# A change to a kernel

A Trainium2 kernel in Tile. Each change is traced through the code before it is run; then its result is given, and at the end why.

## The inputs

From the reference program:

~~~python
D_MODEL = 2048
BATCH = 1
SEQ = 512
DEPTH = 1
SGU_WIDTH = D_MODEL // 2
SGU_CHUNK = 128
SGU_GROUPS = 8
SGU_GROUP_DIM = SGU_WIDTH // SGU_GROUPS
HY_WIDTH = D_MODEL // 2
HY_ORDER = 2
HY_SHORT = 3
HY_EMB = 33
HY_BANDS = (HY_EMB - 1) // 2
HY_FILTER_HIDDEN = 64
HY_DIRS = 2
HY_DECAY_TARGET = 1e-2
HY_FAST_DECAY = 0.3
HY_SLOW_DECAY = 1.5
HY_FILTER_INIT_SCALE = 0.05
N_BRANCHES = 2
D_FF = 4 * D_MODEL
IN_WIDTH = 2 * SGU_WIDTH + (HY_ORDER + 1) * HY_WIDTH + N_BRANCHES * D_MODEL
N_MOD = 6
DEEPNORM_ALPHA = (2.0 * DEPTH) ** 0.25
DEEPNORM_BETA = (8.0 * DEPTH) ** -0.25
LN_EPS = 1e-5
kernel_name = "hybrid_gmlp_hyena_deepnorm_adaln_block"
~~~

The reference program's inputs, by name, type and shape:

~~~text
x: float32 [1, 512, 2048]
c: float32 [1, 2048]
w_ada: float32 [1, 2048, 12288]
b_ada: float32 [1, 12288]
w_in: float32 [1, 2048, 9216]
b_in: float32 [1, 9216]
sgu_ln_g: float32 [1, 1024]
sgu_ln_b: float32 [1, 1024]
sgu_w: float32 [1, 8, 128, 128]
sgu_b: float32 [1, 8, 128]
hy_conv_w: float32 [1, 3, 3072]
hy_conv_b: float32 [1, 3072]
hy_w1: float32 [1, 33, 64]
hy_b1: float32 [1, 64]
hy_w2: float32 [1, 64, 64]
hy_b2: float32 [1, 64]
hy_freq: float32 [1, 64]
hy_w3: float32 [1, 64, 4096]
hy_skip: float32 [1, 2, 1024]
w_branch_a: float32 [1, 1024, 2048]
w_branch_b: float32 [1, 1024, 2048]
w_o: float32 [1, 2048, 2048]
b_o: float32 [1, 2048]
ln1_g: float32 [1, 2048]
ln1_b: float32 [1, 2048]
w_m1: float32 [1, 2048, 8192]
b_m1: float32 [1, 8192]
w_m2: float32 [1, 8192, 2048]
b_m2: float32 [1, 2048]
ln2_g: float32 [1, 2048]
ln2_b: float32 [1, 2048]
~~~

## The kernel

This version passes the check below.

~~~python
import math
from contextlib import ExitStack
import numpy as np
import concourse.bass as bass
import concourse.tile as tile
from concourse import mybir
from concourse._compat import with_exitstack
from concourse.masks import make_identity
F32 = mybir.dt.float32
F32R = mybir.dt.float32r
AF = mybir.ActivationFunctionType
OP = mybir.AluOpType
PSUM = bass.MemoryType.PSUM
DRAM = bass.MemoryType.DRAM
P = 128
D = 2048
L = 512
KC = D // P
W = 1024
FF = 8192
SLAB = 8
NSLAB = FF // (SLAB * P)
HID = 64
EMB = 33
LN_EPS = 1e-5
ALPHA = 2.0 ** 0.25
N2 = 2 * L
TWO_PI = 2.0 * math.pi
C1 = 6.28125
C2 = float(np.float32(np.round((TWO_PI - C1) * 2.0 ** 21) / 2.0 ** 21))
C3 = float(np.float32(TWO_PI - C1 - C2))
MAGIC = 1.5 * 2.0 ** 23
@with_exitstack
def block_kernel(ctx: ExitStack, tc: tile.TileContext, t):
    nc = tc.nc
    const = ctx.enter_context(tc.tile_pool(name="const", bufs=1))
    heap = ctx.enter_context(tc.tile_pool(name="heap", bufs=39))
    actp = ctx.enter_context(tc.tile_pool(name="actp", bufs=KC))
    wts = ctx.enter_context(tc.tile_pool(name="wts", bufs=3))
    small = ctx.enter_context(tc.tile_pool(name="small", bufs=2))
    dram = ctx.enter_context(tc.tile_pool(name="dram", bufs=1, space=DRAM))
    psum = ctx.enter_context(tc.tile_pool(name="psum", bufs=8, space=PSUM))
    ALL = slice(0, L)
    HALVES = slice(0, L // 2), slice(L // 2, L)
    def slot(name, dt=F32):
        return heap.tile([P, 512], dt, name=name, tag="slot")
    def slot_pair(name):
        return slot(name + "h", F32R), slot(name + "l", F32R)
    def act_pair(kc):
        both = actp.tile([P, 1024], F32R, name=f"act{kc}", tag="act")
        return both[:, 0:512], both[:, 512:1024]
    def bank(name):
        return psum.tile([P, 512], F32, name=name, tag="bank")
    def f32(ap):
        return ap.bitcast(F32)
    def load(dst, src):
        nc.sync.dma_start(dst, src)
        return dst
    def split(src, hi, lo):
        nc.scalar.copy(hi, src)
        nc.vector.tensor_tensor(lo, src, f32(hi), op=OP.subtract)
    def blocks():
        w_in, w_o, w1, w2 = t["w_in"], t["w_o"], t["w_m1"], t["w_m2"]
        for kp in range(8):
            for cg in (4, 5):
                yield w_in, cg, kp
        def groups():
            for cg in (6, 7, 8, 9, 14):
                yield w_in, cg
            for cg in range(4):
                if cg < 3:
                    yield w_in, 15 + cg
                yield t["w_b"], cg
            for cg in (2, 3, 10, 0, 1):
                yield w_in, cg
            for cg in range(4):
                yield t["w_a"], cg
                if cg < 3:
                    yield w_in, 11 + cg
            for cg in (0, 1, 2, 3, 2, 3):
                yield w_o, cg
            for s in range(NSLAB):
                n = SLAB // 4
                for cg in range(n) if s else (0, 1, 0, 1):
                    yield w1, s * n + cg
                for cg in (0, 1, 2, 3) if s < NSLAB - 1 else (0, 1, 2, 3, 2, 3):
                    yield w2, s * 4 + cg
        for w, cg in groups():
            for kp in range(w.shape[1]):
                yield w, cg, kp
    class Weights:
        def __init__(self):
            self.blocks = blocks()
            self.raw, self.ready, self.ahead, self.done = [], [], 1, False
        def load(self):
            w, cg, kp = next(self.blocks, (None, 0, 0))
            if w is None:
                self.done = True
                return
            raw = wts.tile([P, 1024], F32, name="wraw", tag="wraw")
            load(raw, w[cg, kp])
            self.raw.append((raw, (w.name, cg, kp)))
        def prepare(self):
            while self.raw and len(self.ready) <= self.ahead:
                raw, what = self.raw.pop(0)
                hi = wts.tile([P, 1024], F32R, name="whi", tag="whi")
                lo = wts.tile([P, 1024], F32R, name="wlo", tag="wlo")
                split(raw, hi, lo)
                self.ready.append((hi, lo, what))
                self.load()
        def take(self, w, cg, kp):
            self.prepare()
            hi, lo, what = self.ready.pop(0)
            assert what == (w.name, cg, kp), (what, w.name, cg, kp)
            return hi, lo
    weights = Weights()
    background = []
    def dense_steps(out, w, cg, pairs, act, tok=ALL, by_token=False, stages=None, tail=False):
        n = tok.stop - tok.start
        full = [bank(f"d{i}") for i in range(4)]
        out.extend(b[:, :n] for b in full)
        def products(i, kp, hi, lo):
            for j in range(2):
                kc = 2 * kp + j
                ah, al = act[kc]
                first, last = kc == 0, kc == 2 * pairs - 1
                if by_token:
                    s = slice(i * P, (i + 1) * P)
                    c = slice(512 * j, 512 * (j + 1))
                    terms = (ah[:, s], hi[:, c]), (ah[:, s], lo[:, c]), (al[:, s], hi[:, c])
                else:
                    s = slice(512 * j + i * P, 512 * j + (i + 1) * P)
                    terms = (hi[:, s], ah[:, tok]), (hi[:, s], al[:, tok]), (lo[:, s], ah[:, tok])
                for m, (a, b) in enumerate(terms):
                    nc.tensor.matmul(out[i], a, b, start=first and m == 0, stop=last and m == 2)
                if not tail or kp < pairs - 2:
                    yield
        kept = []
        for kp in range(pairs):
            hi, lo = weights.take(w, cg, kp)
            if tail and kp >= pairs - 2:
                kept.append((kp, hi, lo))
                if len(kept) == 2:
                    for i in range(4):
                        for k_ in kept:
                            for _ in products(i, *k_):
                                pass
                        for f in (stages or {}).get("tail", ()) if i == 1 else ():
                            f()
            else:
                live = [products(i, kp, hi, lo) for i in range(4)]
                for _ in range(2):
                    for g in live:
                        next(g)
            for f in (stages or {}).get(kp, ()):
                f()
            if background:
                background.pop(0)()
            yield
    def dense(*args, **kw):
        out = []
        for _ in dense_steps(out, *args, **kw):
            pass
        return out
    def rstd_of(var):
        ve, sd, y, q, r = (small.tile(list(var.shape), F32, name=f"rs{k}", tag=f"rs{k}") for k in range(5))
        nc.vector.tensor_scalar(ve, var, 0.0, LN_EPS, op0=OP.max, op1=OP.add)
        nc.scalar.activation(sd, ve, AF.Sqrt)
        nc.vector.reciprocal(y, sd)
        nc.vector.tensor_mul(q, y, y)
        nc.vector.tensor_mul(q, q, ve)
        nc.vector.tensor_scalar(q, q, -0.5, 1.5, op0=OP.mult, op1=OP.add)
        nc.vector.tensor_mul(r, y, q)
        return r
    def cload(name, shape):
        return load(const.tile(list(shape), F32, name="c_" + name), t[name])
    hw1 = cload("hw1", (EMB, HID))
    featT = load(slot("featT")[:EMB], t["featT"])
    hcol = cload("hcol", (HID, 3))
    hw2 = cload("hw2", (HID, HID))
    bada = cload("bada", (P, 6, KC))
    cond = const.tile([P, D], F32, name="cond")
    for h in range(4):
        c_ = slice(512 * h, 512 * (h + 1))
        load(cond[:, c_], t["c"][:, c_].broadcast_to([P, 512]))
    ident = const.tile([P, P], F32, name="ident")
    make_identity(nc, ident)
    inv_d = const.tile([P, 1], F32, name="inv_d")
    nc.vector.memset(inv_d, 1.0 / D)
    mean4 = const.tile([P, P], F32, name="mean4")
    nc.vector.memset(mean4, 1.0 / 512.0)
    dots = const.tile([P, 6, KC, 2], F32, name="dots")
    mod = const.tile([P, 6, KC], F32, name="mod")
    class Modulation:
        def __init__(self, order, room=lambda: 0):
            self.order, self.raw, self.room = [(m, kc, h) for m, kc in order for h in range(2)], [], room
        def load(self):
            early = sum(r[0] for r in self.raw)
            more = early < min(self.room(), 8)
            if self.order and (more or len(self.raw) - early < 3):
                m, kc, h = self.order.pop(0)
                if more:
                    raw = actp.tile([P, 1024], F32, name="araw", tag="act")
                else:
                    raw = wts.tile([P, 1024], F32, name="araw", tag="araw")
                load(raw, t["ada"][m, kc, h])
                self.raw.append((more, raw, m, kc, h))
        def step(self):
            _, raw, m, kc, h = self.raw.pop(0)
            nc.vector.scalar_tensor_tensor(raw, raw, 1.0, cond[:, 1024 * h:1024 * (h + 1)], op0=OP.mult,
                                           op1=OP.mult, accum_out=dots[:, m, kc, h:h + 1])
            if len(self.raw) < 8:
                self.load()
    def mod_sum(m, kc):
        nc.vector.tensor_tensor(mod[:, m, kc], dots[:, m, kc, 0], dots[:, m, kc, 1], op=OP.add)
        nc.vector.tensor_tensor(mod[:, m, kc], mod[:, m, kc], bada[:, m, kc], op=OP.add)
    spec = dram.tile([2, 2, 4, 2, P, 512], F32, name="spec")
    hfb = const.tile([HID, 2], F32, name="hfb")
    nc.vector.tensor_scalar(hfb, hcol[:, 0:2], hcol[:, 2:3], None, op0=OP.mult)
    class Sine:
        def __init__(self, w, x, hid, out):
            self.out = out[:HID]
            ps = bank("flt")
            nc.tensor.matmul(ps[:HID], w, x, start=True, stop=True)
            nc.scalar.activation(self.out, ps[:HID], AF.Identity, bias=hfb[:, hid:hid + 1], scale=hcol[:, 2:3])
        def finish(self):
            s, k = self.out, slot("sine_k")[:HID]
            nc.vector.tensor_scalar(k, s, 1.0 / TWO_PI, MAGIC, op0=OP.mult, op1=OP.add)
            nc.vector.tensor_scalar(k, k, -MAGIC, None, op0=OP.add)
            for c in (C1, C2, C3):
                nc.vector.scalar_tensor_tensor(s, k, -c, s, op0=OP.mult, op1=OP.add)
            nc.vector.tensor_scalar(s, s, math.pi, -math.pi, op0=OP.min, op1=OP.max)
            nc.scalar.activation(s, s, AF.Sin)
            return s
    def table(name, tiles):
        out = [load(slot(name), t[name][i]) for i in range(tiles)]
        def columns(k):
            return out[k // 4][:, k % 4 * P:(k % 4 + 1) * P]
        return columns
    class Forward:
        def __init__(self, src, cs):
            self.src, self.cs = src, cs
        def minus(self, out, a, b):
            if self.cs:
                nc.vector.scalar_tensor_tensor(out, a, -1.0, b, op0=OP.mult, op1=OP.add)
            else:
                nc.vector.tensor_tensor(out, a, b, op=OP.subtract)
        def even(self):
            ee = bank("f_ee")
            nc.tensor.matmul(ee, fc(4 * self.cs), self.src[0], start=True, stop=True)
            self.e0, self.ea = slot("bf_e0"), slot("bf_ea")
            nc.scalar.copy(self.e0, ee)
            self.eo = bank("f_eo")
            nc.tensor.matmul(self.eo, fc(4 * self.cs + 1), self.src[2], start=True, stop=True)
        def odd(self):
            self.o = []
            for cols in ((2, 3), (6, 8)) if self.cs == 0 else ((6, 7), (2, 9)):
                o = bank("f_o")
                for i, k in enumerate(cols):
                    nc.tensor.matmul(o, fc(k), self.src[2 * i + 1], start=(i == 0), stop=(i == 1))
                self.o.append(o)
        def sums(self, tiles):
            nc.vector.tensor_tensor(self.ea, self.e0, self.eo, op=OP.add)
            self.minus(self.e0, self.e0, self.eo)
            for half, e in enumerate((self.ea, self.e0)):
                o = self.o[half]
                nc.vector.tensor_tensor(tiles[half], e, o, op=OP.add)
                self.minus(tiles[2 + half], e, o)
    PARTS = [(o, hf, cs) for o, hf in ((1, 1), (1, 0), (0, 0), (0, 1)) for cs in range(2)]
    class Filters:
        def __init__(self):
            self.one = Sine(hw1, featT, 0, slot("sine"))
            self.a2 = slot("sine")
            nc.gpsimd.memset(self.a2[HID:], 0.0)
            nc.gpsimd.memset(self.a2[HID:HID + 1, 0:1], 1.0)
            self.src, self.raw, self.stores, self.kept, self.win = [], [], [], {}, []
        def middle(self):
            self.two = Sine(hw2, self.one.finish(), 1, self.a2)
        def ready(self):
            self.two.finish()
            self.a2 = self.a2.rearrange("h (p k) -> h k p", k=4)
        def fetch(self, n):
            o, hf, cs = PARTS[n]
            if cs == 0:
                w = [slot("w3") for _ in range(2)]
                for d in range(2):
                    load(w[d][:HID], t["w3"][o, hf, d])
                both = slot("w3p")
                load(both[HID:HID + 1], t["skip"][o, hf:hf + 1])
                self.raw.append((w, both))
            if n in (0, 2):
                for i in (2, 3) if hf else (0, 1):
                    self.win.append(load(actp.tile([P, 1024], F32, name="win", tag="act"), t["win"][i]))
        def mixed(self, n):
            if n % 2 == 0:
                self.w, self.sum = self.raw.pop(0)
                wf, wb = (w[:HID] for w in self.w)
                nc.gpsimd.tensor_tensor(self.sum[:HID], wf, wb, op=OP.add)
                nc.gpsimd.tensor_tensor(wf, wf, wb, op=OP.subtract)
        def taps(self, n):
            hf, cs = PARTS[n][1:]
            k, w = (HID, self.w[0]) if cs else (HID + 1, self.sum)
            src = []
            for cl in range(4):
                ps = bank("flt")
                nc.tensor.matmul(ps, self.a2[:k, cl, :], w[:k], start=True, stop=True)
                x = slot("flt")
                nc.scalar.copy(x, ps)
                win = self.win[2 * (1 - hf) + cl // 2][:, cl % 2 * 512:(cl % 2 + 1) * 512]
                nc.gpsimd.tensor_tensor(x, x, win, op=OP.mult)
                src.append(x)
            self.src.append(src)
        def store(self):
            for dst, x in self.stores:
                nc.sync.dma_start(dst, x)
            self.stores = []
        def transform(self, n):
            o, hf, cs = PARTS[n]
            sp = [slot("spec") for _ in range(4)]
            fw = Forward(self.src.pop(0), cs)
            fw.even()
            fw.odd()
            def finish():
                fw.sums(sp)
                if o or hf:
                    self.stores.extend((spec[o, hf, i, cs], sp[i]) for i in range(4))
                else:
                    self.kept[hf, cs] = sp
            return finish
    h1 = []
    def first_input(kc, xt):
        mod_sum(slice(0, 2), kc)
        hi, lo = act_pair(kc)
        sc, sh = mod[:, 1, kc:kc + 1], mod[:, 0, kc:kc + 1]
        nc.scalar.activation(hi, xt, AF.Identity, bias=sh, scale=sc)
        nc.scalar.activation(xt, xt, AF.Identity, bias=sh, scale=sc)
        nc.gpsimd.tensor_tensor(lo, xt, f32(hi), op=OP.subtract)
        h1.append((hi, lo))
    def short_conv(ps, which, hf):
        out = []
        for i in range(4):
            n = 8 * which + 4 * hf + i
            z, y = slot("hz"), slot("hy")
            nc.scalar.activation(z, ps[i], AF.Identity, bias=bin_c[:, 16 + n:17 + n], scale=1.0)
            nc.scalar.activation(y, ps[i], AF.Identity, bias=cb[:, n:n + 1], scale=hcw[:, n, 1:2])
            nc.vector.scalar_tensor_tensor(y[:, 1:], z[:, :L - 1], hcw[:, n, 0:1], y[:, 1:],
                                           op0=OP.mult, op1=OP.add)
            nc.vector.scalar_tensor_tensor(y[:, :L - 1], z[:, 1:], hcw[:, n, 2:3], y[:, :L - 1],
                                           op0=OP.mult, op1=OP.add)
            out.append(y)
        return out
    flt = Filters()
    silu = [slot("silu") for _ in range(4)]
    quarters = [cond[:, 512 * h:512 * (h + 1)] for h in range(4)]
    for s_, c_ in zip(silu, quarters):
        nc.scalar.activation(s_, c_, AF.Sigmoid)
    ada = Modulation(((m, kc) for kc in range(KC) for m in range(2)), lambda: KC - 2 - len(h1) - (4 if flt.win else 0))
    for _ in range(3):
        ada.load()
    flt.fetch(0)
    flt.middle()
    for s_, c_ in zip(silu, quarters):
        nc.vector.tensor_tensor(c_, c_, s_, op=OP.mult)
    for m in (1, 4):
        nc.vector.tensor_scalar(bada[:, m], bada[:, m], 1.0, None, op0=OP.add)
    flt.ready()
    xt = []
    def x_load():
        if len(xt) < KC:
            xt.append(load(slot("xT"), t["xT"][len(xt)]))
    def x_chunk():
        x_load()
        for _ in range(4):
            ada.step()
        first_input(len(h1), xt[len(h1)])
    x_load()
    fc = table("fwd", 3)
    for _ in range(5):
        ada.load()
    flt.mixed(0)
    flt.taps(0)
    flt.mixed(1)
    for n in range(8):
        if n == 0:
            flt.fetch(2)
        if n < 5:
            flt.fetch(n + 3)
        if n < 7:
            flt.taps(n + 1)
        if n < 6:
            flt.mixed(n + 2)
        sums = flt.transform(n)
        x_chunk()
        if n == 0:
            x_chunk()
        if n < 7:
            flt.store()
        sums()
        if 4 <= n < 7:
            weights.load()
        if n == 6:
            weights.prepare()
    flt.win = []
    weights.ahead = 2
    ps_v = [], []
    two = [dense_steps(ps, t["w_in"], 4 + i, 8, h1) for i, ps in enumerate(ps_v)]
    yv = []
    for kp in range(8):
        if kp < 7:
            weights.prepare()
            x_chunk()
        for i, group in enumerate(two):
            next(group)
            if kp == 7:
                next(group, None)
                yv.append(short_conv(ps_v[i], 0, i))
        if kp == 1:
            bin_c = cload("bin", (P, 72))
            hcw = cload("hcw", (P, 24, 4))
            cb = const.tile([P, 24], F32, name="cb")
        if kp == 4:
            nc.vector.tensor_tensor(cb, hcw[:, :, 1], bin_c[:, 16:40], op=OP.mult)
            nc.vector.tensor_tensor(cb, cb, hcw[:, :, 3], op=OP.add)
    flt.store()
    def to_tokens(src, cl, dst):
        ps = bank("tr")
        for i in range(4):
            nc.tensor.transpose(ps[:, i * P:(i + 1) * P], src[i].rearrange("c (p k) -> c k p", k=4)[:, cl, :], ident)
        x = slot("tok")
        nc.scalar.copy(x, ps)
        dst.append(x)
    class Conv:
        def __init__(self, o, hf):
            self.o, self.hf, self.u, self.c, self.s, self.k = o, hf, [], [], [], []
        def odd(self):
            self.fw = [Forward(self.u, cs) for cs in range(2)]
            got = []
            for cs in range(2):
                one, three, x, y = bank("f_1"), bank("f_3"), slot("odd"), slot("odd")
                nc.tensor.matmul(three, fc(4 * cs + 3), self.u[3], start=True, stop=True)
                nc.scalar.copy(x, three)
                nc.tensor.matmul(one, fc(4 * cs + 2), self.u[1], start=True, stop=True)
                nc.vector.tensor_tensor(y, one, x, op=OP.add)
                nc.vector.tensor_tensor(x, one, x, op=OP.subtract)
                got.append((y, x))
            (ca, sb), (sa, cb) = got
            self.fw[0].o, self.fw[1].o = (ca, cb), (sa, sb)
        def even(self, cs):
            fw, out = self.fw[cs], (self.c, self.s)[cs]
            fw.even()
            out.extend([slot("fw"), slot("fw"), *fw.o])
            fw.sums(out)
        def fetch(self, i):
            if self.o or self.hf:
                self.k.append([load(slot("spec"), spec[self.o, self.hf, i, cs]) for cs in range(2)])
            else:
                self.k.append([flt.kept[self.hf, cs][i] for cs in range(2)])
        def times(self, i):
            ck, sk = self.k[i]
            c_, s_, x = self.c[i], self.s[i], slot("prod")
            nc.vector.tensor_tensor(x, s_, sk, op=OP.mult)
            nc.vector.tensor_tensor(sk, c_, sk, op=OP.mult)
            nc.vector.tensor_tensor(c_, c_, ck, op=OP.mult)
            nc.vector.tensor_tensor(s_, s_, ck, op=OP.mult)
            nc.vector.tensor_tensor(c_, c_, x, op=OP.subtract)
            nc.vector.tensor_tensor(s_, s_, sk, op=OP.add)
        def fold(self, part):
            def both(a, b):
                s = slot("sum")
                nc.vector.tensor_tensor(s, a, b, op=OP.add)
                nc.vector.tensor_tensor(a, a, b, op=OP.subtract)
                return s, a
            if part < 2:
                x = (self.c, self.s)[part]
                a, am = both(x[0], x[2])
                b, bm = both(x[1], x[3])
            if part == 0:
                self.ce, self.co = both(a, b)
                self.ca, self.cb = am, bm
            elif part == 1:
                self.so, self.se = both(am, bm)
                self.sa, self.sb = a, b
            else:
                x1, x3 = both(self.ca, self.sb)
                y1, y3 = both(self.sa, self.cb)
                self.y = (self.ce, self.se), (x1, y1), (self.co, self.so), (x3, y3)
    COLUMN = 0, 2, 1, 3
    def inverse(y, cl, gate, dst):
        ps = bank("inv")
        for cs in range(2):
            nc.tensor.matmul(ps, ic(4 * cs + COLUMN[cl]), y[cl][cs], start=(cs == 0), stop=(cs == 1))
        nc.vector.tensor_tensor(gate, ps, gate, op=OP.mult)
        dst.append(gate)
    Bp = []
    def inverse_T(conv, i, gate):
        s = slice(i * P, (i + 1) * P)
        ps = bank("inv2")
        for cl in range(4):
            for cs in range(2):
                nc.tensor.matmul(ps[:, cl * P:(cl + 1) * P], conv.y[cl][cs][:, s], ic(4 * cs + COLUMN[cl]),
                                 start=(cs == 0), stop=(cs == 1))
        g = gate.rearrange("c (p k) -> c p k", k=4)
        nc.vector.tensor_tensor(g, ps.rearrange("c (k p) -> c p k", k=4), g, op=OP.mult)
        bh, bl = slot_pair("B")
        split(gate, bh, bl)
        Bp.append((bh, bl))
    def do(f, *args):
        return lambda: f(*args)
    c1, c2 = [Conv(0, hf) for hf in range(2)], [Conv(1, hf) for hf in range(2)]
    xg = [], []
    def into(conv, src):
        return {1: [do(to_tokens, src, cl, conv.u) for cl in range(2)],
                2: [do(to_tokens, src, cl, conv.u) for cl in range(2, 4)],
                3: [do(conv.odd)], 4: [do(conv.even, 0), do(conv.fetch, 0)], 5: [do(conv.even, 1), do(conv.fetch, 1)],
                6: [do(conv.times, 0), do(conv.fetch, 2)], 7: [do(conv.times, 1), do(conv.fetch, 3)]}
    def between(conv):
        return {0: [do(conv.times, 2)], 1: [do(conv.times, 3)], 2: [do(conv.fold, 0)], 3: [do(conv.fold, 1)],
                4: [do(conv.fold, 2)]}
    def out_of(conv, gate, dst, after):
        return {1: [do(to_tokens, gate, cl, dst) for cl in range(2)],
                2: [do(to_tokens, gate, cl, dst) for cl in range(2, 4)],
                3: [lambda: [inverse(conv.y, cl, dst[cl], got) for cl in (0, 2)]],
                4: [lambda: [inverse(conv.y, cl, dst[cl], got) for cl in (1, 3)], lambda: after.u.extend(dst)],
                6: [do(after.odd)], 7: [do(after.even, 0)]}
    def merged(*parts):
        out = {}
        for p_ in parts:
            for k, v in p_.items():
                out.setdefault(k, []).extend(v)
        return out
    got = []
    yx0 = short_conv(dense(t["w_in"], 6, 8, h1, stages=into(c1[0], yv[0])), 1, 0)
    yx1 = short_conv(dense(t["w_in"], 7, 8, h1, stages=merged(between(c1[0]), into(c1[1], yv[1]))), 1, 1)
    ic = table("inv", 2)
    def last(conv):
        return {1: [do(conv.even, 1), do(conv.fetch, 0)], 2: [do(conv.times, 0), do(conv.fetch, 1)],
                3: [do(conv.times, 1), do(conv.fetch, 2)], 4: [do(conv.times, 2), do(conv.fetch, 3)],
                5: [do(conv.times, 3)], 6: [do(conv.fold, 0)], 7: [do(conv.fold, 1), do(conv.fold, 2)]}
    def back(conv, gates, first):
        return {first + i: [do(inverse_T, conv, i, gates[i])] for i in range(4)}
    x20 = short_conv(dense(t["w_in"], 8, 8, h1, stages=merged(
        between(c1[1]), out_of(c1[0], yx0, xg[0], c2[0]))), 2, 0)
    x21 = short_conv(dense(t["w_in"], 9, 8, h1, stages=merged(last(c2[0]), out_of(c1[1], yx1, xg[1], c2[1]))), 2, 1)
    ada = Modulation((m, kc) for m in (2, 4, 3, 5) for kc in range(KC))
    def gate(branch, cg, stages=None):
        ps = dense(t["w_in"], 10 + 4 * branch + cg, 8, h1, stages=stages)
        out = []
        for i in range(4):
            n = 40 + 16 * branch + 4 * cg + i
            s_ = slot("sg")
            nc.scalar.activation(s_, ps[i], AF.Sigmoid, bias=bin_c[:, n:n + 1], scale=1.0)
            out.append(s_)
        return out
    gates = [gate(1, 0, merged(last(c2[1]), back(c2[0], x20, 2)))]
    for _ in range(3):
        ada.load()
    background.extend([ada.step] * 96 + [lambda: (ada.step(), ada.step())] * 16)
    mix = []
    for cg in range(4):
        if cg < 3:
            gates.append(gate(1, cg + 1, back(c2[1], x21, 1) if cg == 0 else None))
        sg = gates.pop(0)
        ps = dense(t["w_b"], cg, 4, Bp)
        for i in range(4):
            nc.vector.tensor_tensor(sg[i], sg[i], ps[i], op=OP.mult)
            mix.append(sg[i])
    zv = [[None, None] for _ in range(4)]
    mv = const.tile([P, 4, 2], F32, name="mv")
    st = const.tile([P, 4, 2, 6], F32, name="st")
    for hf in range(2):
        bb = load(slot("bvb"), t["b_v"][hf:hf + 1].broadcast_to([P, 512]))
        ps = dense(t["w_in"], 2 + hf, 8, h1, by_token=True)
        for i in range(4):
            zv[i][hf] = slot(f"zv{i}{hf}")
            nc.vector.tensor_tensor(zv[i][hf], ps[i], bb, op=OP.add)
        for i in range(4):
            nc.scalar.activation(zv[i][hf], zv[i][hf], AF.Gelu)
        for i in range(4):
            nc.vector.bn_stats(st[:, i, hf], zv[i][hf])
    def normed():
        for i in range(4):
            nc.vector.bn_aggr(mv[:, i], st[:, i])
        return rstd_of(mv[:, :, 1])
    def norm_rows(hf):
        return [load(slot("sln"), t[n][hf:hf + 1].broadcast_to([P, 512])) for n in ("sgu_g", "sgu_lb")]
    def norm(hf, i):
        (lg, lb), z = ln_rows[hf], zv[i][hf]
        nc.vector.tensor_scalar(z, z, mv[:, i, 0:1], rv[:, i:i + 1], op0=OP.subtract, op1=OP.mult)
        nc.vector.tensor_tensor(z, z, lg, op=OP.mult)
        nc.vector.tensor_tensor(z, z, lb, op=OP.add)
    def rows(hf):
        sgu_rows[hf] = load(slot("sw"), t["sgu_w"][hf]), load(slot("sb"), t["sgu_b"][hf:hf + 1].broadcast_to([P, 512]))
    def spatial(hf, k, out):
        sw, sb = sgu_rows[hf]
        s = slice(k * P, (k + 1) * P)
        ps = bank("mix")
        for i in range(4):
            nc.tensor.matmul(ps[:, i * P:(i + 1) * P], zv[i][hf][:, s], sw[:, s], start=True, stop=True)
        m_ = slot("mixed")
        nc.vector.tensor_tensor(m_.rearrange("c (n q) -> c n q", n=4), ps.rearrange("c (n q) -> c n q", n=4),
                                sb[:, None, s].to_broadcast([P, 4, P]), op=OP.add)
        out.append(m_)
    Ap = []
    mixed = [], []
    sgu_rows = [None, None]
    rv = normed()
    ln_rows = [norm_rows(hf) for hf in range(2)]
    stages = {1 + i: [do(norm, 0, i)] for i in range(4)}
    stages.update({5: [do(norm, 1, 0)], 6: [do(norm, 1, 1), do(rows, 0)], 7: [do(norm, 1, 2), do(norm, 1, 3)]})
    sg = gate(0, 0, stages)
    for hf in range(2):
        stages = {k: [do(spatial, k // 3, i, mixed[k // 3]) for i in (2 * (k % 3) - 2, 2 * (k % 3) - 1)]
                  for k in (1, 2, 4, 5)} if hf == 0 else {}
        if hf == 0:
            stages[3] = [do(rows, 1)]
        ps = dense(t["w_in"], hf, 8, h1, stages=stages)
        for i in range(4):
            u, n = slot("u"), 4 * hf + i
            nc.scalar.activation(u, ps[i], AF.Gelu, bias=bin_c[:, n:n + 1], scale=1.0)
            nc.vector.tensor_tensor(mixed[hf][i], mixed[hf][i], u, op=OP.mult)
        for u in mixed[hf]:
            Ap.append(slot_pair("A"))
            split(u, *Ap[-1])
    mp = []
    def parts(kc):
        hi, lo = act_pair(kc)
        split(mix[kc], hi, lo)
        mp.append((hi, lo))
    for cg in range(4):
        if cg:
            sg = gate(0, cg)
        ps = dense(t["w_a"], cg, 4, Ap,
                   stages={k: [do(parts, 3 * k + j) for j in range(3)] for k in range(4)} if cg == 3 else None)
        for i in range(4):
            m_ = mix[4 * cg + i]
            nc.vector.tensor_tensor(sg[i], sg[i], ps[i], op=OP.mult)
            nc.vector.tensor_tensor(m_, m_, sg[i], op=OP.add)
    assert not background
    for m in (2, 4, 3, 5):
        mod_sum(m, slice(0, KC))
    for kc in range(12, KC):
        parts(kc)
    class Norm:
        def __init__(self):
            self.s, self.s2, self.shift = slot("ln_s"), slot("ln_s2"), slot("ln_k")
            self.rs, self.mr = slot("ln_r"), slot("ln_m")
            self.rest = []
        def first(self, chunks):
            tot = slot("ln_t")
            nc.vector.tensor_tensor(tot, chunks[0], chunks[1], op=OP.add)
            for c_ in chunks[2:]:
                nc.vector.tensor_tensor(tot, tot, c_, op=OP.add)
            ps = bank("ln_shift")
            nc.tensor.matmul(ps, mean4, tot, start=True, stop=True)
            nc.scalar.copy(self.shift, ps)
        def shifted(self, c_):
            nc.vector.tensor_tensor(c_, c_, self.shift, op=OP.subtract)
        def add(self, chunks, fresh=False, tok=ALL):
            s, s2 = self.s[:, tok], self.s2[:, tok]
            sq = []
            for c_ in chunks:
                sq.append(s2 if fresh and not sq else slot("ln_sq")[:, tok])
                nc.scalar.activation(sq[-1], c_, AF.Square)
            for i, c_ in enumerate(chunks):
                if fresh and i == 0:
                    nc.gpsimd.tensor_copy(s, c_)
                else:
                    nc.gpsimd.tensor_tensor(s, s, c_, op=OP.add)
                    nc.vector.tensor_tensor(s2, s2, sq[i], op=OP.add)
        def add_last(self, chunks, tok):
            for c_ in chunks:
                sq = slot("ln_sq")[:, tok]
                nc.scalar.activation(sq, c_, AF.Square)
                self.rest.append((c_, sq))
        def sums(self, tok):
            ps = bank("ln_ps")
            for k, acc in enumerate((self.s, self.s2)):
                for i in range(2):
                    c0 = tok.start + i * P
                    parts = [acc[:, c0:c0 + P]] + [x[k][:, i * P:(i + 1) * P] for x in self.rest]
                    for j, x in enumerate(parts):
                        nc.tensor.matmul(ps[:, 2 * k + i:2 * k + i + 1], x, inv_d, start=(j == 0),
                                         stop=(j == len(parts) - 1))
            self.rest = []
            v, m = (small.tile([P, 2], F32, name=f"ln_{k}", tag=f"ln_{k}") for k in "vm")
            nc.vector.tensor_copy(m, ps[:, 0:2])
            nc.vector.tensor_mul(v, m, m)
            nc.vector.tensor_tensor(v, ps[:, 2:4], v, op=OP.subtract)
            r = rstd_of(v)
            nc.vector.scalar_tensor_tensor(m, m, -1.0, r, op0=OP.mult, op1=OP.mult)
            self.cols = r, m
        def spread(self, tok):
            ps = bank("ln_b")
            for k, src in enumerate(self.cols):
                for i in range(2):
                    c0 = (2 * k + i) * P
                    nc.tensor.matmul(ps[:, c0:c0 + P], src[:, i:i + 1].to_broadcast([P, P]), ident,
                                     start=True, stop=True)
            nc.scalar.copy(self.rs[:, tok], ps[:, 0:256])
            nc.scalar.copy(self.mr[:, tok], ps[:, 256:512])
        def scale(self, x, tok):
            nc.vector.tensor_tensor(x, x, self.rs[:, tok], op=OP.mult)
        def move(self, x, tok, eng):
            eng.tensor_tensor(x, x, self.mr[:, tok], op=OP.add)
    warm = small.tile([P, 1], F32, name="warm", tag="warm")
    nc.scalar.activation(warm, inv_d, AF.Sqrt)
    cols = cload("cols", (P, 6, KC))
    bm1 = cload("bm1", (P, FF // P))
    b_o, ln1_g, ln1_b, b_m2, ln2_g, ln2_b = (cols[:, i] for i in range(6))
    lnc = const.tile([P, 5, KC], F32, name="lnc")
    gbo, a2, s2, ag, ab = (lnc[:, i] for i in range(5))
    g1, sc2, sh2, g2 = mod[:, 2], mod[:, 4], mod[:, 3], mod[:, 5]
    nc.vector.tensor_mul(gbo, g1, b_o)
    nc.vector.tensor_mul(a2, ln1_g, sc2)
    nc.vector.tensor_mul(s2, ln1_b, sc2)
    nc.vector.tensor_tensor(s2, s2, sh2, op=OP.add)
    nc.vector.tensor_scalar(ag, ln1_g, ALPHA, None, op0=OP.mult)
    nc.vector.tensor_mul(ab, g2, b_m2)
    nc.vector.scalar_tensor_tensor(ab, ln1_b, ALPHA, ab, op0=OP.mult, op1=OP.add)
    r1 = []
    ln1 = Norm()
    def residual_load(cg):
        r1.extend(load(slot("xr"), t["xT"][n]) for n in range(4 * cg, 4 * cg + 4))
    def residual(n):
        nc.scalar.activation(r1[n], r1[n], AF.Identity, bias=gbo[:, n:n + 1], scale=ALPHA)
    def add_to(ln, ps, gate_, cg, count, tok=ALL, last=False):
        xs = [r1[n][:, tok] for n in range(4 * cg, 4 * cg + 4)]
        for i, x in enumerate(xs):
            nc.vector.scalar_tensor_tensor(x, ps[i], gate_[:, 4 * cg + i:4 * cg + i + 1], x, op0=OP.mult, op1=OP.add)
        if last:
            ln.add_last(xs, tok)
        elif count:
            ln.add(xs, tok=tok)
    def first_group(ln):
        ln.first(r1[:4])
        for x in r1[:4]:
            ln.shifted(x)
        ln.add(r1[:4], True)
    h2 = []
    def normal_1(k, tok):
        ln1.scale(r1[k][:, tok], tok)
        ln1.move(r1[k][:, tok], tok, nc.gpsimd)
    def second_input(k, tok, between=None):
        if k == len(h2):
            h2.append(act_pair(k))
        x = r1[k][:, tok]
        hi, lo = (h[:, tok] for h in h2[k])
        h = slot("h2")[:, tok]
        nc.gpsimd.tensor_scalar(h, x, a2[:, k:k + 1], s2[:, k:k + 1], op0=OP.mult, op1=OP.add)
        nc.scalar.activation(hi, x, AF.Identity, bias=s2[:, k:k + 1], scale=a2[:, k:k + 1])
        if between is not None:
            normal_1(between, tok)
        nc.vector.tensor_tensor(lo, h, f32(hi), op=OP.subtract)
    def normal_both(k, tok):
        if k < 2:
            normal_1(k, tok)
        else:
            second_input(k - 2, tok, k if k < KC else None)
    def spread_over(step, tok, first, k0=0, k1=KC, n=2):
        return {first + i // n: [do(step, k0 + j, tok) for j in range(i, min(i + n, k1 - k0))]
                for i in range(0, min(k1 - k0, n * (8 - first)), n)}
    def prepare(cg, k):
        return {k: [do(residual, 4 * cg + i) for i in range(4)],
                k + 1: [do(ln1.shifted, r1[4 * cg + i]) for i in range(4)] if cg else []}
    w_o = t["w_o"]
    residual_load(0)
    add_to(ln1, dense(w_o, 0, 8, mp, stages=merged(prepare(0, 4), {5: [do(residual_load, 1)]})), g1, 0, False)
    add_to(ln1, dense(w_o, 1, 8, mp, stages=merged(
        {1: [do(first_group, ln1)]}, prepare(1, 2), {5: [do(residual_load, 2)]})), g1, 1, True)
    tok_0, tok_1 = HALVES
    for tok in HALVES:
        for cg in (2, 3):
            stages = {}
            if tok is tok_0:
                stages = prepare(cg, 2)
                if cg == 2:
                    stages[5] = [do(residual_load, 3)]
            elif cg == 2:
                stages = merged({1: [do(ln1.sums, tok_0)], 2: [do(ln1.spread, tok_0)]},
                                spread_over(normal_1, tok_0, 3, n=4))
            else:
                stages = spread_over(second_input, tok_0, 1)
            add_to(ln1, dense(w_o, cg, 8, mp, tok, stages=stages, tail=cg == 3), g1, cg, True, tok)
    def hidden(ps, n0, f, tok=ALL):
        for i in range(4):
            n = n0 + i
            if len(f) <= i + n0 % SLAB:
                f.append(slot_pair("f"))
            fh, fl = (x[:, tok] for x in f[i + n0 % SLAB])
            r = slot("relu")[:, tok]
            nc.scalar.activation(r, ps[i], AF.Relu, bias=bm1[:, n:n + 1], scale=1.0)
            nc.scalar.activation(fh, r, AF.Square)
            nc.vector.tensor_tensor(r, r, r, op=OP.mult)
            nc.vector.tensor_tensor(fl, r, f32(fh), op=OP.subtract)
    def skip_path(k, _):
        nc.gpsimd.tensor_scalar(r1[k], r1[k], ag[:, k:k + 1], ab[:, k:k + 1], op0=OP.mult, op1=OP.add)
    def normal_2(k, tok):
        if k < KC:
            ln2.scale(r1[k][:, tok], tok)
        if 0 <= k - 1 < KC:
            ln2.move(r1[k - 1][:, tok], tok, nc.vector if k % 3 == 0 else nc.gpsimd)
        if k >= 2:
            x = r1[k - 2][:, tok]
            nc.scalar.activation(x, x, AF.Identity, bias=ln2_b[:, k - 2:k - 1], scale=ln2_g[:, k - 2:k - 1])
            nc.sync.dma_start(t["out"][k - 2][:, tok], x)
    w1, w2 = t["w_m1"], t["w_m2"]
    n1 = SLAB // 4
    for s in range(NSLAB):
        f = []
        if s:
            for cg in range(n1):
                hidden(dense(w1, s * n1 + cg, 8, h2), SLAB * s + 4 * cg, f)
        else:
            plans = [merged({0: [do(second_input, k, tok_0) for k in (14, 15)], 1: [do(ln1.sums, tok_1)],
                             2: [do(ln1.spread, tok_1)]}, spread_over(normal_both, tok_1, 4, 0, 8)),
                     spread_over(normal_both, tok_1, 0, 8, KC + 2), None, spread_over(skip_path, None, 0)]
            for i, stages in enumerate(plans):
                hidden(dense(w1, i % 2, 8, h2, HALVES[i // 2], stages=stages), 4 * (i % 2), f, HALVES[i // 2])
        if s < NSLAB - 1:
            for cg in range(4):
                add_to(None, dense(w2, 4 * s + cg, SLAB // 2, f), g2, cg, False)
            continue
        ln2 = Norm()
        def part(cg, tok=ALL, stages=None, last=False):
            ps = dense(w2, 4 * s + cg, SLAB // 2, f, tok, stages=stages, tail=cg == 3)
            add_to(ln2, ps, g2, cg, cg > 0, tok, last)
        def shift(*cgs):
            return [do(ln2.shifted, r1[n]) for cg in cgs for n in range(4 * cg, 4 * cg + 4)]
        early, late = HALVES
        part(0)
        part(1, stages={1: [do(first_group, ln2)] + shift(1), 2: shift(2), 3: shift(3)})
        part(2, early)
        part(3, early)
        part(2, late, {1: [do(ln2.sums, early)], 3: [do(ln2.spread, early)] + [do(normal_2, k, early) for k in range(2)]})
        part(3, late, {k: [do(normal_2, i, early) for i in range(4 * k + 2, 4 * k + 6)] for k in range(4)}, True)
        ln2.sums(late)
        ln2.spread(late)
        for k in range(KC + 2):
            normal_2(k, late)
def _transforms():
    k, p = np.arange(128), np.arange(128)
    def angles(cl):
        return math.pi * (((2 * k[None, :] + 1) * (4 * p + cl)[:, None]) % (2 * N2)) / N2
    cols = [fn(angles(cl)) for fn in (np.cos, np.sin) for cl in (0, 2, 1, 3)]
    fwd = np.zeros((3, 128, 512), np.float32)
    inv = np.zeros((2, 128, 512), np.float32)
    for i, m in enumerate(cols + [-cols[7], -cols[3]]):
        fwd[i // 4, :, i % 4 * 128:(i % 4 + 1) * 128] = m
        if i < 8:
            inv[i // 4, :, i % 4 * 128:(i % 4 + 1) * 128] = m.T / L
    return fwd, inv
def _features():
    f = np.float32
    tt = np.linspace(0.0, 1.0, L).astype(f)[:, None]
    omega = f(2.0 * math.pi) * np.arange(L, dtype=f)[:, None] / f(L)
    bands = np.linspace(1e-4, (EMB - 1) // 2 - 1, (EMB - 1) // 2).astype(f)[None, :]
    arg = (bands * omega).astype(f)
    feats = np.concatenate([tt, np.cos(arg), -np.sin(arg)], axis=-1).astype(f)
    lo, hi = math.log(1e-2) / 1.5, math.log(1e-2) / 0.3
    deltas = np.abs(np.linspace(lo, hi, W)).astype(f)[None, :]
    win = np.exp((-tt * deltas).astype(f)).astype(f)
    return np.ascontiguousarray(feats.T), win
def _blocks(w, pairs_last=True):
    k, n = w.shape
    a = w.reshape(k // 256, 2, 128, n // 512, 512).transpose(3, 0, 2, 1, 4)
    return np.ascontiguousarray(a).reshape(n // 512, k // 256, 128, 1024)
def _layout(x, c, w_ada, b_ada, w_in, b_in, sgu_ln_g, sgu_ln_b, sgu_w, sgu_b,
            hy_conv_w, hy_conv_b, hy_w1, hy_b1, hy_w2, hy_b2, hy_freq, hy_w3, hy_skip,
            w_branch_a, w_branch_b, w_o, b_o, ln1_g, ln1_b,
            w_m1, b_m1, w_m2, b_m2, ln2_g, ln2_b):
    con = np.ascontiguousarray
    col = lambda v: con(v.reshape(-1, 128).T)
    feats, win = _features()
    fwd, inv = _transforms()
    a = {}
    a["c"] = con(c)
    a["featT"], a["fwd"], a["inv"] = feats, fwd, inv
    a["win"] = con(win.reshape(128, 2, 2, 2, 512).transpose(3, 1, 0, 2, 4)).reshape(4, 128, 1024)
    a["hw1"], a["hw2"] = con(hy_w1[0]), con(hy_w2[0])
    a["hcol"] = con(np.stack([hy_b1[0], hy_b2[0], hy_freq[0]], axis=1))
    a["w3"] = con(hy_w3[0].reshape(HID, 2, 2, 2, 512).transpose(2, 3, 1, 0, 4))
    a["skip"] = con(hy_skip[0].reshape(2, 2, 512))
    a["xT"] = con(x[0].T).reshape(KC, 128, L)
    a["ada"] = con(w_ada[0].T.reshape(6, KC, 128, 2, 1024).transpose(0, 1, 3, 2, 4))
    a["bada"] = con(b_ada[0].reshape(6, KC, 128).transpose(2, 0, 1))
    a["w_in"] = _blocks(w_in[0])
    a["bin"] = col(b_in[0])
    a["b_v"] = con(b_in[0][W:2 * W]).reshape(2, 512)
    cw = np.concatenate([hy_conv_w[0], hy_conv_b[0][None]], axis=0)
    a["hcw"] = con(cw.reshape(4, 24, 128).transpose(2, 1, 0))
    a["sgu_g"], a["sgu_lb"] = con(sgu_ln_g[0]).reshape(2, 512), con(sgu_ln_b[0]).reshape(2, 512)
    a["sgu_w"] = con(sgu_w[0].reshape(2, 4, 128, 128).transpose(0, 3, 1, 2)).reshape(2, 128, 512)
    a["sgu_b"] = con(sgu_b[0]).reshape(2, 512)
    a["w_a"], a["w_b"], a["w_o"] = _blocks(w_branch_a[0]), _blocks(w_branch_b[0]), _blocks(w_o[0])
    vecs = np.stack([b_o[0], ln1_g[0], ln1_b[0], b_m2[0], ln2_g[0], ln2_b[0]])
    a["cols"] = con(vecs.reshape(6, KC, 128).transpose(2, 0, 1))
    a["w_m1"], a["bm1"] = _blocks(w_m1[0]), col(b_m1[0])
    m2 = w_m2[0].reshape(NSLAB, SLAB // 2, 2, 128, 4, 512).transpose(0, 4, 1, 3, 2, 5)
    a["w_m2"] = con(m2).reshape(NSLAB * 4, SLAB // 2, 128, 1024)
    return a
def kernel(**inputs):
    import concourse.bacc as _bacc
    from concourse.bass_utils import run_bass_kernel_spmd as _run
    arrays = _layout(**{k: np.asarray(v) for k, v in inputs.items()})
    nc = _bacc.Bacc("TRN2", target_bir_lowering=False, num_devices=1)
    t, feed = {}, {}
    for name, a in arrays.items():
        feed[f"in_{name}"] = a
        t[name] = nc.dram_tensor(f"in_{name}", a.shape, mybir.dt.from_np(a.dtype), kind="ExternalInput").ap()
    t["out"] = nc.dram_tensor("out_0", (KC, 128, L), F32, kind="ExternalOutput").ap()
    with tile.TileContext(nc) as tc:
        with tc.manual_schedule():
            block_kernel(tc, t)
    r = _run(nc, [feed], core_ids=[0])
    return np.ascontiguousarray(np.asarray(r.results[0]["out_0"]).reshape(D, L).T)[None]
~~~

## The check

Each version is built for the chip and then run in the instruction-level simulator with its race detector on. The run must end, and the outputs must be finite and agree with the reference within bounds. A version can fail by a data race, a semaphore race, a deadlock, NaN or inf, wrong values, a read of memory that it has not written, or a refusal by the build. The simulator fills memory that was never written with NaN and refuses most reads of bytes that still belong to an earlier tile. Tile gives a tile its slot at its first write; tiles of one tag take their slots in the order in which the code first writes them, while other ready work may be reordered; a deadlock over slots is found when the kernel is built. The race detector takes semaphore waits and drains, with what follows from them, as order. Queue order serves between TensorE's matmuls and transposes, except in the row-tile case below; on another engine it does not order a compute instruction's write after an earlier compute instruction's read, whatever the distance. It also counts as data races, when nothing orders them, two engines on one PSUM bank and 32-partition quadrant, reads included; two matmuls from different row tiles of one tiling mode into one bank and quadrant; and two Pool instructions in which different Q7 cores both read or both write the same 16 partitions, the cores being counted from each operand's start partition. A wait on an engine's compute instruction covers its earlier compute instructions. Most reads of SBUF or PSUM bytes last written under another tensor's name are refused, padding included.

## Change 1, to the kernel above

~~~diff
--- before.py
+++ after.py
@@ -83,7 +83,7 @@
                 n = SLAB // 4
                 for cg in range(n) if s else (0, 1, 0, 1):
                     yield w1, s * n + cg
-                for cg in (0, 1, 2, 3) if s < NSLAB - 1 else (0, 1, 2, 3, 2, 3):
+                for cg in (0, 1, 2, 3):
                     yield w2, s * 4 + cg
         for w, cg in groups():
             for kp in range(w.shape[1]):
@@ -91,7 +91,8 @@
     class Weights:
         def __init__(self):
             self.blocks = blocks()
-            self.raw, self.ready, self.ahead, self.done = [], [], 1, False
+            self.raw, self.ready, self.kept, self.used = [], [], {}, set()
+            self.ahead, self.done = 1, False
         def load(self):
             w, cg, kp = next(self.blocks, (None, 0, 0))
             if w is None:
@@ -100,17 +101,25 @@
             raw = wts.tile([P, 1024], F32, name="wraw", tag="wraw")
             load(raw, w[cg, kp])
             self.raw.append((raw, (w.name, cg, kp)))
+        def tiles(self, what):
+            if what[0] == t["w_m2"].name and what[1] >= NSLAB * 4 - 2:
+                both = [actp.tile([P, 1024], F32R, name="wkeep", tag="act") for _ in range(2)]
+                self.kept[what] = both
+                return both
+            return [wts.tile([P, 1024], F32R, name=n, tag=n) for n in ("whi", "wlo")]
         def prepare(self):
             while self.raw and len(self.ready) <= self.ahead:
                 raw, what = self.raw.pop(0)
-                hi = wts.tile([P, 1024], F32R, name="whi", tag="whi")
-                lo = wts.tile([P, 1024], F32R, name="wlo", tag="wlo")
+                hi, lo = self.tiles(what)
                 split(raw, hi, lo)
                 self.ready.append((hi, lo, what))
                 self.load()
         def take(self, w, cg, kp):
+            if (w.name, cg, kp) in self.used:
+                return self.kept[w.name, cg, kp]
             self.prepare()
             hi, lo, what = self.ready.pop(0)
+            self.used.update(k for k in self.kept if k == what)
             assert what == (w.name, cg, kp), (what, w.name, cg, kp)
             return hi, lo
     weights = Weights()
@@ -653,8 +662,8 @@
             ps = bank("ln_shift")
             nc.tensor.matmul(ps, mean4, tot, start=True, stop=True)
             nc.scalar.copy(self.shift, ps)
-        def shifted(self, c_):
-            nc.vector.tensor_tensor(c_, c_, self.shift, op=OP.subtract)
+        def shifted(self, c_, eng=nc.vector):
+            eng.tensor_tensor(c_, c_, self.shift, op=OP.subtract)
         def add(self, chunks, fresh=False, tok=ALL):
             s, s2 = self.s[:, tok], self.s2[:, tok]
             sq = []
@@ -812,8 +821,9 @@
                 hidden(dense(w1, s * n1 + cg, 8, h2), SLAB * s + 4 * cg, f)
         else:
             plans = [merged({0: [do(second_input, k, tok_0) for k in (14, 15)], 1: [do(ln1.sums, tok_1)],
-                             2: [do(ln1.spread, tok_1)]}, spread_over(normal_both, tok_1, 4, 0, 8)),
-                     spread_over(normal_both, tok_1, 0, 8, KC + 2), None, spread_over(skip_path, None, 0)]
+                             2: [do(ln1.spread, tok_1)]}, spread_over(normal_both, tok_1, 3, 0, 7, 1)),
+                     spread_over(normal_both, tok_1, 0, 7, 15, 1),
+                     spread_over(normal_both, tok_1, 0, 15, KC + 2, 1), spread_over(skip_path, None, 0)]
             for i, stages in enumerate(plans):
                 hidden(dense(w1, i % 2, 8, h2, HALVES[i // 2], stages=stages), 4 * (i % 2), f, HALVES[i // 2])
         if s < NSLAB - 1:
@@ -824,15 +834,15 @@
         def part(cg, tok=ALL, stages=None, last=False):
             ps = dense(w2, 4 * s + cg, SLAB // 2, f, tok, stages=stages, tail=cg == 3)
             add_to(ln2, ps, g2, cg, cg > 0, tok, last)
-        def shift(*cgs):
-            return [do(ln2.shifted, r1[n]) for cg in cgs for n in range(4 * cg, 4 * cg + 4)]
+        def shift(cg, eng=nc.vector):
+            return [do(ln2.shifted, r1[n], eng) for n in range(4 * cg, 4 * cg + 4)]
         early, late = HALVES
         part(0)
-        part(1, stages={1: [do(first_group, ln2)] + shift(1), 2: shift(2), 3: shift(3)})
-        part(2, early)
+        part(1, stages={1: [do(first_group, ln2)], 2: shift(1), 3: shift(2, nc.gpsimd)})
+        part(2, early, {0: shift(3, nc.gpsimd)})
         part(3, early)
-        part(2, late, {1: [do(ln2.sums, early)], 3: [do(ln2.spread, early)] + [do(normal_2, k, early) for k in range(2)]})
-        part(3, late, {k: [do(normal_2, i, early) for i in range(4 * k + 2, 4 * k + 6)] for k in range(4)}, True)
+        part(2, late, merged({1: [do(ln2.sums, early)], 2: [do(ln2.spread, early)]}, spread_over(normal_2, early, 3, n=4)))
+        part(3, late, {k: [do(normal_2, i, early) for i in range(4 * k + 4, min(4 * k + 8, KC + 2))] for k in range(4)}, True)
         ln2.sums(late)
         ln2.spread(late)
         for k in range(KC + 2):
~~~

### Trace

1. The hunks in order.
 - `blocks()`: the last slab now yields w2 groups 0..3 once, without the second 2, 3.
 - `Weights.__init__`: adds `kept` and `used`.
 - `tiles`: w_m2 groups 30 and 31 go to pool `actp`, tag `act`; all others go to `whi`/`wlo`.
 - `take`: returns a kept pair on second use.
 - `Norm.shifted`: takes an engine.
 - `plans`: `spread_over` is called with n=1 and new k ranges, touching `r1` and `h2` in tok_1.
 - `shift`: takes one cg and an engine, and the stages move.
 - Last slab: `spread_over(normal_2, early, 3, n=4)` and a shifted start in part 3.

2. `blocks()` against the takes. With s=7, cg is 28, 29, 30, 31, with kp 0..3 each. The takes come from part(0)=28, part(1)=29, part(2, early)=30, part(3, early)=31, then 30 and 31 again. On the first take of ("in_w_m2",30,0), `used` lacks it, so `prepare` runs, the front of `ready` is popped, and the key enters `used`. On the second take the first line returns `self.kept[...]`, a list of two that unpacks as hi, lo. The assert holds on every first take, and after 31/3 `ready` and `raw` are empty. The streams agree.

3. Are there enough `act` slots? The kept tiles number 2 groups × 4 kp × 2 = 16, and `bufs=KC` is 16. The `h2` pairs fill the same 16 slots until the last w1 matmul (group 15, kp 7). With `ahead = 2` at most three blocks are ready, so block 30/0 is split around the takes of group 29, after all matmuls of group 15 are in the program. The ScalarE copy into a kept slot waits on earlier TensorE work. That work needs only blocks split earlier on ScalarE, so no cycle forms. The last reads of kept tiles are in part(3, late), and nothing asks for a 17th tile afterwards. Tile size is 4 KiB as for the other `act` tiles, so space is unchanged.

4. `shifted` on `nc.gpsimd`: the operands are `r1[n]` and `self.shift`, both SBUF fp32. PSUM is not touched, so the Trainium skill's PSUM section, which bars GpSimd from PSUM, is not offended. `default eng=nc.vector` resolves, since `nc` is bound when the class is defined.

5. Are the shifts before their use? `first_group` writes `self.shift` at part 1 stage 1. shift(1) at stage 2 precedes `add_to` of part 1. shift(2) at stage 3 precedes `add_to` of part 2. shift(3) at part(2, early) stage 0 precedes part 3. Each chunk is shifted once over all 512 columns, before either half is accumulated. In order.

6. `spread_over(normal_2, early, 3, n=4)`: the range is `range(0, min(16, 4*5), 4)` = 0, 4, 8, 12, which gives stages 3, 4, 5, 6. This dense has `SLAB // 2` = 4 pairs, so only stage 3 runs, with k=0..3. Does the next part pick up at 4? Its stage 0 covers 4..7, stage 1 covers 8..11, stage 2 covers 12..15 and stage 3 covers 16..17 (min(20, 18)). The whole set 0..17 runs once.

7. The `plans` hunk needs the same arithmetic. The definition is `spread_over(step, tok, first, k0=0, k1=KC, n=2)` with `for i in range(0, min(k1 - k0, n * (8 - first)), n)`. The old first call had first 4, k0 0, k1 8, n 2: min(8, 8) = 8, so k=0..7 at stages 4..7. The new call `spread_over(normal_both, tok_1, 3, 0, 7, 1)` has first=3, k1-k0=7, n=1, so min(7, 1*5) = 5. Thus i = 0..4, at stages 3, 4, 5, 6, 7, with k = 0, 1, 2, 3, 4. k=5 and k=6 are cut off.

8. Does another plan take them? Plan 1 is `spread_over(normal_both, tok_1, 0, 7, 15, 1)`: min(8, 8) = 8, so k=7..14 at stages 0..7. Plan 2 is `0, 15, KC + 2, 1`: min(3, 8) = 3, so k=15, 16, 17 at stages 0..2. Plan 3 is `skip_path` only. Nothing calls `normal_both(5, tok_1)` or `normal_both(6, tok_1)`.

9. What those calls would have done: `normal_both(5)` is `second_input(3, tok_1, 5)`, and `normal_both(6)` is `second_input(4, tok_1, 6)`. So `h2[3]` and `h2[4]`, hi and lo, are never written in columns 256..511. `r1[5]` and `r1[6]` also miss `normal_1` there. Could the missing halves be filled elsewhere? `second_input` for tok_0 (w_o group 3 late, plus 14 and 15 in plan 0) writes only `h[:, tok]` with tok = 0..255. No other line writes `h2`.

10. First reader: i=2, `dense(w1, 0, 8, h2, HALVES[1])`. At kp=1, j=1, kc=3, the terms are `(hi[:, s], ah[:, tok])` with tok 256..511 of `h2[3]`. Those bytes are in an `act` slot whose previous tenant was an `mp` pair from `parts`. The current tile got the slot when its tok_0 half was written, so its tok_1 columns hold only the earlier tile's data. The simulator refuses such a read.

11. Does the build stop before that? The tile has a first write (tok_0), so it has a slot, and the matmul gets its waits from the accesses that exist. The printed lines show no check for a partly written tile. No shape or dtype is illegal.

12. The late rows of plan 2: `second_input(13)` at stage 0, 14 at stage 1 and 15 at stage 2 precede their reads at kp=6 (kc 13) and kp=7 (kc 14, 15). `second_input(12)` is plan 1's last. `normal_1(15)` runs as `between` of k=15, before `second_input(15)`. These are sound. For `r1[7]`, `normal_both(7)` calls `normal_1(7)` and `second_input(5)`, which reads an unnormalised `r1[5]`. That is a finite wrong value, and it feeds the same matmul group.

13. Weighing: the weight retention, the pool use and the moved shifts hold. The dropped k=5, 6 is certain on every schedule. It would also make values wrong, but the stale read of `h2[3][:, 256:512]` by TensorE comes before any output is compared. The forecast is a refused read of another tile's data.

Verdict before the run: it reads memory that it has not written, or goes out of bounds (chance of passing: 2 in 100).

### Result

The version read memory that it had not written, or went out of bounds.

~~~text
RuntimeError: Attempt to read data for sbuf tensor act3_9478 (id: 1383) accessed memory that's potentially conflicting with
  - act3_7784 (line 50, id: 1177)
~~~

## Trying a fix

Steps 7 to 10 found it: `act3_9478` (id 1383) is `h2[3]`, whose columns 256..511 were never written, and `act3_7784` (id 1177, line 50) is the slot's earlier `mp` tile. The dropped k=5, 6 must run; moving the range bounds keeps one call per stage.

~~~diff
--- before.py
+++ after.py
@@ -822,7 +822,7 @@
         else:
             plans = [merged({0: [do(second_input, k, tok_0) for k in (14, 15)], 1: [do(ln1.sums, tok_1)],
-                             2: [do(ln1.spread, tok_1)]}, spread_over(normal_both, tok_1, 3, 0, 7, 1)),
-                     spread_over(normal_both, tok_1, 0, 7, 15, 1),
-                     spread_over(normal_both, tok_1, 0, 15, KC + 2, 1), spread_over(skip_path, None, 0)]
+                             2: [do(ln1.spread, tok_1)]}, spread_over(normal_both, tok_1, 3, 0, 5, 1)),
+                     spread_over(normal_both, tok_1, 0, 5, 13, 1),
+                     spread_over(normal_both, tok_1, 0, 13, KC + 2, 1), spread_over(skip_path, None, 0)]
             for i, stages in enumerate(plans):
                 hidden(dense(w1, i % 2, 8, h2, HALVES[i // 2], stages=stages), 4 * (i % 2), f, HALVES[i // 2])
~~~

The ranges now give 5, 8 and 5 calls, so k=0..17 runs once. Plan 2 writes `h2[11]` to `h2[15]` at stages 0 to 4, before their reads at kp 5, 6 and 7. Its short-lived `h2` slots fit beside 16 `r1`, 16 `f` and two `ln1` tiles in 39. The remaining risk is a fault in the kept weights or moved shifts, first exercised now; the code shows none. Chance of passing: 90 in 100.

The patched version passed the check.

The run confirms that the clipped ranges were the fault: with bounds 5 and 13 the version passes, though it was not run on a chip. The patch cures it by restoring the two missing calls and adds no other order. Nothing of the change is given up; plan 2 now carries five calls where change 1 gave it three. The kept weights and moved shifts passed only together with the rest, so no hunk is proven alone.

## Why change 1 failed

The deciding rule is the check's: most reads of bytes that still belong to an earlier tile are refused, and TensorE's read of `h2[3][:, 256:512]` is one of them. A first write to one half gives a tile its slot but fills no other column. Before the change, the plans called `spread_over` with `n=2` from stage 4, whose four stages held exactly k = 0 to 7, and the next plan began at 8, so no index was lost.

By the code a chip would be harmed too: it would multiply stale operands, since no instruction fills them (not run).

The trace in hindsight. The forecast was right. Step 7 decided it, with the cut at min(7, 5) = 5. Steps 8 and 10 hold as well, and the run bore out the refused read. The earlier tenant in step 10 is sound: the `mp` pairs filled all 16 `act` slots before `h2` took them. The result also shows that the build did not refuse the version, as step 11 expected. The second fault of step 12, `second_input(5)` on an unnormalised `r1[5]`, holds in the failing version; the patched version calls `normal_both` for 5 and 6, so it does not have it.

To carry over. When a change splits work over stages with a helper that clips to the stages left, compute each call's clipped range, leave out the stages that its `dense` never reaches, and check that the ranges join without a gap, then look up what each missing index would have written.
